# A change to a kernel

A Trainium2 kernel in raw Bass for eight cores. Each change is traced through the code before it is run; then its result is given, and at the end why.

## The inputs

From the reference program:

~~~python
D_MODEL = 1024
BATCH = 8
SEQ = 2048
DEPTH = 1
DEC_BATCH = 128
DEC_SEQ = 1
PAST_LEN = 16384
PAGE_SIZE = 128
POOL_WINDOWS = (2, 4, 8, 16)
N_POOL_GROUPS = len(POOL_WINDOWS)
POOL_WIDTH = D_MODEL // 2
POOL_GROUP = POOL_WIDTH // N_POOL_GROUPS
POOL_STATE = max(POOL_WINDOWS) - 1
GMLP_WIDTH = D_MODEL // 2
N_GMLP_GROUPS = 4
GMLP_GROUP = GMLP_WIDTH // N_GMLP_GROUPS
CHUNK = 128
D_FF = -(-8 * D_MODEL // (3 * 256)) * 256
IN_WIDTH = POOL_WIDTH + 2 * GMLP_WIDTH + 2 * D_MODEL
EPS = 1e-6
kernel_name = "pool_gmlp_gated_hybrid_step"
def setup_inputs(seed: int = 0) -> dict:
    key = jax.random.key(seed)
    ks = jax.random.split(key, 20)
    f32 = jnp.float32
    def nrm(k, shape, scale):
        return jax.random.normal(k, shape, f32) * scale
    def gain(k, shape):
        return 1.0 + 0.02 * jax.random.normal(k, shape, f32)
    return {
        "x_prompt": nrm(ks[0], (BATCH, SEQ, D_MODEL), 1.0),
        "x_sample": nrm(ks[1], (DEC_BATCH, DEC_SEQ, D_MODEL), 1.0),
        "state_pool": nrm(ks[2], (DEPTH, DEC_BATCH, POOL_STATE, POOL_WIDTH), 1.0),
        "w_in": nrm(ks[3], (DEPTH, D_MODEL, IN_WIDTH), D_MODEL ** -0.5),
        "g_mix": gain(ks[4], (DEPTH, D_MODEL)),
        "w_pool": nrm(ks[5], (DEPTH, N_POOL_GROUPS, POOL_GROUP, POOL_GROUP), POOL_GROUP ** -0.5),
        "s_pool": gain(ks[6], (DEPTH, POOL_WIDTH)),
        "w_s": nrm(ks[7], (DEPTH, N_GMLP_GROUPS, CHUNK, CHUNK), CHUNK ** -0.5),
        "b_s": gain(ks[8], (DEPTH, N_GMLP_GROUPS, CHUNK)),
        "g_v": gain(ks[9], (DEPTH, GMLP_WIDTH)),
        "w_pool_out": nrm(ks[10], (DEPTH, POOL_WIDTH, D_MODEL), POOL_WIDTH ** -0.5),
        "w_gmlp_out": nrm(ks[11], (DEPTH, GMLP_WIDTH, D_MODEL), GMLP_WIDTH ** -0.5),
        "w_out": nrm(ks[12], (DEPTH, D_MODEL, D_MODEL), D_MODEL ** -0.5),
        "g_ffn": gain(ks[13], (DEPTH, D_MODEL)),
        "w_gate": nrm(ks[14], (DEPTH, D_MODEL, D_FF), D_MODEL ** -0.5),
        "w_up": nrm(ks[15], (DEPTH, D_MODEL, D_FF), D_MODEL ** -0.5),
        "w_down": nrm(ks[16], (DEPTH, D_FF, D_MODEL), D_FF ** -0.5),
        "g_final": gain(ks[17], (D_MODEL,)),
    }
~~~

## The kernel

This version passes the check below. Parts that the changes do not touch are left out, as marked.

~~~python
import numpy as np
from contextlib import ExitStack
import concourse.bass as bass
import concourse.mybir as mybir
from concourse.bass_utils import run_bass_kernel_spmd
F32 = mybir.dt.float32
BF16 = mybir.dt.bfloat16
AF = mybir.ActivationFunctionType
ALU = mybir.AluOpType
D = 1024
DFF = 2816
NF = DFF // 128
SEQ = 2048
NSMP = 16
NCORES = 8
TPS = 1024
NSUP = SEQ // TPS
TW = TPS + NSMP
EPS = 1e-6
NBANK = 8
NU = 22
UE = 1024
NFT = 6
NHB = 3
NCOL = 96
UNITS = {'v': 4, 'a': 4, 'u': 4, 'po': 4, 'e': 20, 'wo': 8, 'h': 44, 'd': 22}
# ... lines 27 to 31 left out
NUNIT = _n
class Sig:
    def __init__(self, handle, step):
        self.handle = handle
        self.step = step
        self.n = 0
        self.at = {}
    def up(self, key):
        self.n += self.step
        self.at[key] = self.n
        return self.handle, self.step
class Still:
    def __getattr__(self, name):
        return lambda *a, **k: self
class Eng:
    def __init__(self, e, counting):
        self.e = e
        self.counting = counting
        self.past = {}
    def wait_ge(self, sig, key):
        v = sig.at.get(key, 0) if self.counting else sig.at[key]
        if self.past.get(sig, 0) < v:
            self.past[sig] = v
            if not self.counting:
                self.e.wait_ge(sig.handle, v)
def build_nc():
    nc = bass.Bass("TRN2", target_bir_lowering=False)
    def din(name, shape):
        return nc.dram_tensor(name, list(shape), F32, kind="ExternalInput").ap()
    def dout(name, shape):
        return nc.dram_tensor(name, list(shape), F32, kind="ExternalOutput").ap()
# ... lines 63 to 88 left out
    with es:
        def sb(name, shape, dt):
            return es.enter_context(nc.sbuf_tensor(name, list(shape), dt))
        def ps(name, shape, dt):
            return es.enter_context(nc.psum_tensor(name, list(shape), dt))
# ... lines 94 to 96 left out
        AB = sb("AB", [128, 4 * 528], F32)
# ... lines 98 to 103 left out
        MP = sb("MP", [128, 4, D], BF16)
# ... lines 105 to 145 left out
        PS = [ps("ps%d" % i, [128, 512], F32) for i in range(NBANK)]
        PSB = [p[:, :].bitcast(BF16).rearrange("p (k t) -> p k t", k=8) for p in PS]
        sigs = []
        def signal(name, step=1):
            sig = Sig(es.enter_context(nc.semaphore(name)), step)
            sigs.append(sig)
            return sig
# ... lines 153 to 200 left out
        landed_w = [signal("landed_w%d" % i, 16) for i in range(NU)]
        landed_x = [signal("landed_x%d" % i, 16) for i in range(9)]
        landed_xs = [signal("landed_xs%d" % i, 16) for i in range(4)]
        landed_c = {n: signal("landed_" + n, 16) for n in (
# ... lines 205 to 208 left out
        def unit(s, what, i=0):
            if s == 0:
                return UNIT0[what] + i
            return NUNIT + UNIT0[what] + i - (UNITS['po'] if UNIT0[what] > UNIT0['po'] else 0)
        NFETCH = 2 * NUNIT - UNITS['po']
        def unit_source(n):
            m = n if n < NUNIT else n - NUNIT
            return m if n < NUNIT or m < UNIT0['po'] else m + UNITS['po']
        def unit_view(s, what, i, k):
            return ring[:, unit(s, what, i) % NU, :].rearrange("p (k m) -> p k m", k=k)
        def tiles(s):
            return [(i, 128, i * 128) for i in range(8)] + ([(8, NSMP, TPS)] if s == 1 else [])
        def chunks(s):
            if s == 1:
                return [(0, 384, [0, 1, 2]), (384, 384, [3, 4, 5]), (768, 256 + NSMP, [6, 7, 8])]
            return [(0, 512, [0, 1, 2, 3]), (512, 512, [4, 5, 6, 7])]
        def chunk_of(s, t):
            return next(i for i, c in enumerate(chunks(s)) if t in c[2])
        def rows(t):
            return 128 if t < 8 else NSMP
        def wo_order(s):
            ts = tiles(s)
            return ts if s == 0 else ts[:3] + ts[8:] + ts[3:8]
        def down_order(s):
            ts = tiles(s)
            if s == 0:
                return [(h, t) for h in (0, 1) for t in ts]
            return [(0, t) for t in ts[:6] + ts[8:] + ts[6:8]] + [(1, t) for t in ts[8:] + ts[:8]]
        def gate_order(s):
            return [(s, d, ci) for q in range(4) for ci in range(len(chunks(s))) for d in (2 * q, 2 * q + 1)]
        def ffn_order(s):
            groups = [(0, 1, 2, 3)] + [(f, f + 1) for f in range(4, NF, 2)]
            return [(f, ci) for fs in groups for ci in range(len(chunks(s))) for f in fs]
        LASTC = {0: 1, 1: 2}
        def norm_src(key):
            kind, s, t = key
            return xstage[t % 4] if kind == 'm' and s == 1 and t < 8 else xbuf[:rows(t), t, :]
# ... lines 246 to 252 left out
        def col(key):
            k = cols.setdefault(key, len(cols))
            assert k < NCOL
            return slice(k, k + 1)
        def hb_slot(key):
            return hb_of.setdefault(key, len(hb_of) % NHB)
        def ft_slot(key):
            return ft_of.setdefault(key, len(ft_of) % NFT)
        def ps_of(key):
            return PS[bank_of.get(key, 0)]
        def psb_of(key):
            return PSB[bank_of.get(key, 0)]
        def a_buffer(q, g):
            return AB[:, g * 528:(g + 1) * 528] if q < 2 else AB[:, (g % 2) * 1056:(g % 2) * 1056 + 1040]
        def seg_chunks(q):
            return [(0, q)] if q < 2 else [(1, ci) for ci in range(3)]
        def pe_program(pe):
            nbank = [0]
            def bank(key, sig, of):
                b = nbank[0] % NBANK
                nbank[0] += 1
                bank_of[key] = b
                if b in bank_read:
                    pe.wait_ge(*bank_read[b])
                bank_read[b] = (sig, of)
                return b
            def weights(s, what, i, k):
                n = unit(s, what, i)
                pe.wait_ge(landed_w[n % NU], n)
                return unit_view(s, what, i, k)
            bank_read.clear()
            def transposes(key):
                r = rows(key[2])
                b = bank(('tr',) + key, act_hT, key)
                pe.wait_ge(dve_h, key)
                ins = None
                for kc in range(8):
                    ins = pe.e.transpose(out=PSB[b][:, kc, :r], in_=hb[:r, hb_slot(key), kc * 128:(kc + 1) * 128],
                                         identity=ident_b[:r, :r])
                ins.then_inc(*pe_tr.up(key))
            def v_piece(s, t, i):
                if i == 0:
                    bank(('v', s, t), act_gv, (s, t))
                    pe.wait_ge(act_hT, ('m', s, t))
                w = weights(s, 'v', i, 2)
                for k in (0, 1):
                    ins = pe.e.matmul(out=ps_of(('v', s, t))[:, :], lhsT=hT[:, 2 * i + k, t * 128:(t + 1) * 128],
                                      rhs=w[:, k, :], start=(i + k == 0), stop=(2 * i + k == 7))
                if i == 3:
                    ins.then_inc(*pe_v.up((s, t)))
                unit_read[unit(s, 'v', i)] = (pe_v, (s, t))
# ... lines 304 to 313 left out
            def a_piece(s, g, ci, i):
                c0, W, tl = chunks(s)[ci]
                k = (s, g, ci)
                if i == 0:
                    b = bank(('a',) + k, act_a, k if 8 not in tl else (g, 's'))
                    for t in tl:
                        pe.wait_ge(act_hT, ('m', s, t))
                w = weights(s, 'a', i, 2)
                for kk in (0, 1):
                    ins = pe.e.matmul(out=ps_of(('a',) + k)[:, :W], lhsT=w[:, kk, g * 128:(g + 1) * 128],
                                      rhs=hT[:, 2 * i + kk, c0:c0 + W], start=(i + kk == 0), stop=(2 * i + kk == 7))
                if i == 3:
                    ins.then_inc(*pe_a.up(k))
                unit_read[unit(s, 'a', i)] = (pe_a, k)
# ... lines 328 to 353 left out
            def pool_matrix(g):
                pe.wait_ge(dve_c, 'wp')
                w = weights(0, 'po', g, 2)
                for h in (0, 1):
                    b = bank(('mf', g, h), act_mf, (g, h))
                    pe.e.matmul(out=PS[b][:, :], lhsT=wpT_b[:, g, :], rhs=w[:, h, :], start=True, stop=True) \
                        .then_inc(*pe_mf.up((g, h)))
                unit_read[unit(0, 'po', g)] = (pe_mf, (g, 1))
            def npp_rows(g):
                b = bank(('np', g), act_np, g)
                for ci in range(3):
                    pe.wait_ge(act_a, (1, g, ci))
                pe.e.transpose(out=PS[b][:15, 0:128], in_=a_buffer(2, g)[:, TPS + 1:TPS + 16],
                               identity=ident_f[:, :]).then_inc(*pe_np.up(g))
            def smp_sums(g):
                b = bank(('smp', g), dve_smp, g)
                pe.wait_ge(landed_c['stb0'], 0)
                pe.wait_ge(landed_c['stb1'], 0)
                pe.wait_ge(landed_c['sel'], 0)
                for i in (0, 1):
                    ins = pe.e.matmul(out=PS[b][:, 0:NSMP], lhsT=stb[:, i, g * 128:(g + 1) * 128], rhs=sel[:, i, g, :],
                                      start=(i == 0), stop=(i == 1))
                ins.then_inc(*pe_smp.up(g))
# ... lines 377 to 422 left out
                    b = bank(('wo',) + key, dve_xo, key)
                    for d in range(8):
                        pe.wait_ge(dve_m, (s, d, chunk_of(s, t)))
                        w = weights(s, 'wo', 4 * half + d // 2, 2)
                        if t < 8:
                            ins = pe.e.matmul(out=PS[b][:r, :], lhsT=mergedT[:, d, c0:c0 + r], rhs=w[:, d % 2, :],
                                              start=(d == 0), stop=(d == 7))
                        else:
                            ins = pe.e.matmul(out=PS[b][32 * (d % 4):32 * (d % 4) + r, :],
                                              lhsT=mergedT[:, d, c0:c0 + r], rhs=w[:, d % 2, :], start=(d < 4),
                                              stop=(d >= 4), skip_group_check=True, tile_position=(0, 32 * (d % 4)))
                        unit_read[unit(s, 'wo', 4 * half + d // 2)] = (pe_wo, key)
                    ins.then_inc(*pe_wo.up(key))
            def ffn_pair(s, f, ci):
                c0, W, tl = chunks(s)[ci]
                j, o, key = f // 2, (f % 2) * 128, (s, f, ci)
                b = bank(('fg',) + key, act_si, key)
                for t in tl:
                    pe.wait_ge(act_hT, ('f', s, t))
                for i in (0, 1):
                    w = weights(s, 'h', 4 * j + i, 4)
                    for kk in range(4):
                        ins = pe.e.matmul(out=PS[b][:, :W], lhsT=w[:, kk, o:o + 128], rhs=hT[:, 4 * i + kk, c0:c0 + W],
                                          start=(i + kk == 0), stop=(i + kk == 4))
                    unit_read[unit(s, 'h', 4 * j + i)] = (pe_fg, key)
                ins.then_inc(*pe_fg.up(key))
                b = bank(('fu',) + key, dve_ac, key)
                for i in (0, 1):
                    w = weights(s, 'h', 4 * j + 2 + i, 4)
                    for kk in range(4):
                        ins = pe.e.matmul(out=PS[b][:, :W], lhsT=w[:, kk, o:o + 128], rhs=hT[:, 4 * i + kk, c0:c0 + W],
                                          start=(i + kk == 0), stop=(i + kk == 4))
                    unit_read[unit(s, 'h', 4 * j + 2 + i)] = (pe_fu, key)
                ins.then_inc(*pe_fu.up(key))
            def down(s, half, t, r, c0, last):
                key = (s, half, t)
                b = bank(('dn',) + key, dve_xd, key)
                for f in range(NF):
                    pe.wait_ge(dve_ac, (s, f, chunk_of(s, t)))
                    w = weights(s, 'd', 11 * half + f // 2, 2)
                    if t < 8:
                        ins = pe.e.matmul(out=PS[b][:r, :], lhsT=actT[:, f, c0:c0 + r], rhs=w[:, f % 2, :],
                                          start=(f == 0), stop=(f == NF - 1))
                    else:
                        ins = pe.e.matmul(out=PS[b][32 * (f % 4):32 * (f % 4) + r, :], lhsT=actT[:, f, c0:c0 + r],
                                          rhs=w[:, f % 2, :], start=(f < 4), stop=(f >= NF - 4), skip_group_check=True,
                                          tile_position=(0, 32 * (f % 4)))
                    if last and f % 2 == 1 and f < NF - 1:
                        ins.then_inc(*pe_du.up((s, half, f // 2)))
                        unit_read[unit(s, 'd', 11 * half + f // 2)] = (pe_du, (s, half, f // 2))
                ins.then_inc(*pe_dn.up(key))
                if last:
                    unit_read[unit(s, 'd', 11 * half + 10)] = (pe_dn, key)
            pe.wait_ge(dve_c, 'ones')
            pe.wait_ge(landed_c['grow'], 0)
            for h in (0, 1):
                b = bank(('bc', h), dve_c, ('gA', h))
                pe.e.matmul(out=PS[b][:, :], lhsT=ones[0:1, :], rhs=gfin[0:1, h * 512:(h + 1) * 512], start=True,
                            stop=True).then_inc(*pe_bc.up(h))
            pe.wait_ge(dve_c, 'ident')
            for t in range(6):
                transposes(('m', 0, t))
            for i in range(4):
                for t in range(4):
                    v_piece(0, t, i)
                if i == 1:
                    transposes(('m', 0, 6))
            for t in range(4, 8):
                if t == 7:
                    transposes(('m', 0, 7))
                for i in range(4):
                    v_piece(0, t, i)
            for i in range(4):
                for g in range(4):
                    a_piece(0, g, 0, i)
            for g in range(4):
                for i in range(4):
                    a_piece(0, g, 1, i)
            for i in range(4):
                for g in range(4):
                    u_piece(0, g, 0, i)
            for g in range(4):
                spatial(0, g, 0)
            for g in range(4):
                for i in range(4):
                    u_piece(0, g, 1, i)
                spatial(0, g, 1)
            for g in range(4):
                pool_matrix(g)
            for s in range(NSUP):
                if s == 1:
                    for t in range(8):
                        for i in range(4):
                            v_piece(1, t, i)
                    v_decode()
                    for g in range(4):
                        for ci in range(3):
                            for i in range(4):
                                a_piece(1, g, ci, i)
                        smp_sums(g)
                        if g > 0:
                            npp_rows(g - 1)
                    for ci in range(3):
                        for g in range(4):
                            for i in range(4):
                                u_piece(1, g, ci, i)
                            if (ci, g) == (0, 0):
                                b = bank(('nps',), act_np, 'nps')
                                for gg in range(4):
                                    pe.wait_ge(act_a, (gg, 's'))
                                    ins = pe.e.transpose(out=PS[b][:NSMP, gg * 128:(gg + 1) * 128], in_=aTs[:, gg, :],
                                                         identity=ident_f[:, :])
                                ins.then_inc(*pe_np.up('nps'))
                                npp_rows(3)
                            spatial(1, g, ci)
                order = gate_order(s)
                gates(order[0])
                gates(order[1])
                for i, k in enumerate(order):
                    products(k)
                    if i + 2 < len(order):
                        gates(order[i + 2])
                ts = wo_order(s)
                fo = ffn_order(s)
                n = len(ts)
                for i, (t, r, c0) in enumerate(ts):
                    w_out_tile(s, t, r, c0)
                    if i >= 2:
                        transposes(('f', s, ts[i - 2][0]))
                ffn_pair(s, *fo[0])
                transposes(('f', s, ts[n - 2][0]))
                ffn_pair(s, *fo[1])
                transposes(('f', s, ts[n - 1][0]))
                for f, ci in fo[2:]:
                    ffn_pair(s, f, ci)
                for i, (half, (t, r, c0)) in enumerate(down_order(s)):
# ... lines 559 to 561 left out
        def act_program(act):
# ... lines 563 to 566 left out
            def norm_square(key):
                r = rows(key[2])
                hi = hb_slot(key)
                if hi in hb_pe:
                    act.wait_ge(pe_tr, hb_pe[hi])
                hb_pe[hi] = key
                act.wait_ge(dve_c, 'ss')
                act.e.activation(out=hb[:r, hi, :], in_=norm_src(key), func=AF.Square, accum_out=ss[:r, col(key)]) \
                    .then_inc(*act_sq.up(key))
            def y_square(s, half, t):
                key = ('y', s, half, t)
                r = rows(t)
                ji = njunk[0] % 2
                njunk[0] += 1
                if ji in junk_of:
                    act.wait_ge(act_sq, junk_of[ji])
                junk_of[ji] = key
                act.wait_ge(dve_xd, (s, half, t))
                act.e.activation(out=junk[:r, ji, :], in_=xbuf[:r, t, half * 512:(half + 1) * 512], func=AF.Square,
                                 accum_out=ss[:r, col(key)]).then_inc(*act_sq.up(key))
            def hT_copy(key):
                kind, s, t = key
                r = rows(t)
                act.wait_ge(pe_tr, key)
                if kind == 'f':
                    act.wait_ge(pe_gb, (s, 7, LASTC[s]))
                if kind == 'm' and s == 1:
                    act.wait_ge(pe_fu, (0, NF - 1, LASTC[0]))
                act.e.activation(out=hT[:, :, t * 128:t * 128 + r], in_=psb_of(('tr',) + key)[:, :, :r], func=AF.Copy) \
                    .then_inc(*act_hT.up(key))
            def ft_take(key, sig, of):
                fi = ft_slot(key)
                if fi in ft_read:
                    act.wait_ge(*ft_read[fi])
                    ft_wait[key] = ft_read[fi]
                ft_read[fi] = (sig, of)
                return fi
            def v_tile(s, t):
                key = ('v', s, t)
                r = rows(t)
                fi = ft_take(key, dve_v, (s, t) if t < 8 else 'out')
                if t < 8:
                    act.wait_ge(pe_v, (s, t))
                    act.e.activation(out=ft[:, fi, :], in_=ps_of(key)[:, :], func=AF.Gelu_apprx_tanh) \
                        .then_inc(*act_gv.up((s, t)))
                else:
                    act.wait_ge(dve_vd, ('v', 3))
                    act.e.activation(out=ft[:r, fi, :], in_=ft[:r, fi, :], func=AF.Gelu_apprx_tanh) \
                        .then_inc(*act_gv.up((s, t)))
                act.wait_ge(act_gv, (s, t))
                act.wait_ge(dve_c, 'ss')
                if s == 1:
                    act.wait_ge(pe_dn, (0, 1, 7))
                act.e.activation(out=vtok[:r, t, :], in_=ft[:r, fi, :], func=AF.Square, accum_out=ss[:r, col(key)]) \
                    .then_inc(*act_sq.up(key))
            def a_copy(s, g, ci):
                c0, W, tl = chunks(s)[ci]
                act.wait_ge(pe_a, (s, g, ci))
                if s == 0:
                    if ci == 1:
                        act.wait_ge(dve_halo, (0, g))
                    act.e.activation(out=a_buffer(ci, g)[:, 16:528], in_=ps_of(('a', s, g, ci))[:, :], func=AF.Copy) \
                        .then_inc(*act_a.up((s, g, ci)))
                    return
                if g >= 2:
                    act.wait_ge(dve_pool, (2, g - 2))
                    act.wait_ge(pe_np, g - 2)
                else:
                    act.wait_ge(dve_halo, (1, 3))
                    act.wait_ge(dve_h, ('m', 1, 7))
                Wp = min(W, TPS - c0)
                act.e.activation(out=a_buffer(2, g)[:, 16 + c0:16 + c0 + Wp], in_=ps_of(('a', s, g, ci))[:, :Wp],
                                 func=AF.Copy).then_inc(*act_a.up((s, g, ci)))
                if Wp < W:
                    act.e.activation(out=aTs[:, g, :], in_=ps_of(('a', s, g, ci))[:, Wp:W], func=AF.Copy) \
                        .then_inc(*act_a.up((g, 's')))
            def u_gelu(s, g, ci):
                W = chunks(s)[ci][1]
                key = ('u', s, g, ci)
                fi = ft_take(key, dve_sg, (g, 's2') if 8 in chunks(s)[ci][2] else (s, g, ci))
                act.wait_ge(pe_u, (s, g, ci))
                act.e.activation(out=ft[:, fi, :W], in_=ps_of(key)[:, :W], func=AF.Gelu_apprx_tanh) \
                    .then_inc(*act_gu.up((s, g, ci)))
            def npp_copy(g):
                act.wait_ge(pe_np, g)
                act.e.activation(out=nppbuf[:15, g * 128:(g + 1) * 128], in_=ps_of(('np', g))[:15, 0:128],
                                 func=AF.Copy).then_inc(*act_np.up(g))
            act.e.dma_start(out=gfin[0:1, :], in_=g_mix[0:1, :]).then_inc(*landed_c['grow'].up(0))
            act.e.dma_start(out=ident_f[:, :], in_=c_ident[:, :]).then_inc(*landed_c['ident'].up(0))
            def x_square(t):
                act.wait_ge(landed_x[t], 0)
                norm_square(('m', 0, t))
            x_square(0)
            x_square(1)
            x_square(2)
            hT_copy(('m', 0, 0))
            x_square(3)
            hT_copy(('m', 0, 1))
            x_square(4)
            hT_copy(('m', 0, 2))
            x_square(5)
            hT_copy(('m', 0, 3))
            hT_copy(('m', 0, 4))
            hT_copy(('m', 0, 5))
            x_square(6)
            hT_copy(('m', 0, 6))
            v_tile(0, 0)
            v_tile(0, 1)
            x_square(7)
            v_tile(0, 2)
            v_tile(0, 3)
            v_tile(0, 4)
            hT_copy(('m', 0, 7))
            for t in range(5, 8):
                v_tile(0, t)
            for ci in (0, 1):
                for g in range(4):
                    a_copy(0, g, ci)
            for ci in (0, 1):
                for g in range(4):
                    u_gelu(0, g, ci)
            for g in range(4):
                for h in (0, 1):
                    act.wait_ge(pe_mf, (g, h))
                    act.e.activation(out=MP[:, g, h * 512:(h + 1) * 512], in_=ps_of(('mf', g, h))[:, :],
                                     func=AF.Copy).then_inc(*act_mf.up((g, h)))
            for s in range(NSUP):
                if s == 1:
                    for t in range(9):
                        v_tile(1, t)
                    for g in range(4):
                        for ci in range(3):
                            a_copy(1, g, ci)
                        if g > 0:
                            npp_copy(g - 1)
                    for ci in range(3):
                        for g in range(4):
                            u_gelu(1, g, ci)
                            if (ci, g) == (0, 0):
                                act.wait_ge(pe_np, 'nps')
                                act.e.activation(out=npsbuf[:NSMP, :], in_=ps_of(('nps',))[:NSMP, :], func=AF.Copy) \
                                    .then_inc(*act_np.up('nps'))
                                npp_copy(3)
                for k in gate_order(s):
                    W = chunks(s)[k[2]][1]
                    fi = ft_take(('ga',) + k, dve_m, k)
                    act.wait_ge(pe_ga, k)
                    act.e.activation(out=ft[:, fi, :W], in_=ps_of(('ga',) + k)[:, :W], func=AF.Sigmoid) \
                        .then_inc(*act_ga.up(k))
                    fi = ft_take(('gb',) + k, dve_m, k)
                    act.wait_ge(pe_gb, k)
                    act.e.activation(out=ft[:, fi, :W], in_=ps_of(('gb',) + k)[:, :W], func=AF.Sigmoid) \
                        .then_inc(*act_gb.up(k))
                def silu(f, ci):
                    W = chunks(s)[ci][1]
                    key = ('f', s, f, ci)
                    fi = ft_take(key, dve_ac, (s, f, ci))
                    act.wait_ge(pe_fg, (s, f, ci))
                    act.e.activation(out=ft[:, fi, :W], in_=ps_of(('fg', s, f, ci))[:, :W], func=AF.Silu) \
                        .then_inc(*act_si.up((s, f, ci)))
                ts = wo_order(s)
                n = len(ts)
                for i, (t, r, c0) in enumerate(ts):
                    act.wait_ge(dve_xo, (s, t, 1))
                    norm_square(('f', s, t))
                    if i >= 2:
                        hT_copy(('f', s, ts[i - 2][0]))
                fo = ffn_order(s)
                silu(*fo[0])
                hT_copy(('f', s, ts[n - 2][0]))
                silu(*fo[1])
                hT_copy(('f', s, ts[n - 1][0]))
                for f, ci in fo[2:]:
                    silu(f, ci)
                do = down_order(s)
                for i in range(len(do) + 1):
                    if s == 0 and i < 9:
                        if i < 8:
                            act.wait_ge(landed_xs[i % 4], i)
                        else:
                            act.wait_ge(landed_x[8], 0)
                        norm_square(('m', 1, i))
                    if i >= 1:
                        y_square(s, do[i - 1][0], do[i - 1][1][0])
                    if s == 0 and 1 <= i <= 9:
                        hT_copy(('m', 1, i - 1))
        def dve_program(dve):
            hb_pe = {}
            def mean(key, r, width):
                dve.wait_ge(act_sq, key)
                dve.e.tensor_scalar(out=ms[:r, col(key)], in0=ss[:r, col(key)], scalar1=1.0 / width, scalar2=EPS,
                                    op0=ALU.mult, op1=ALU.add).then_inc(*dve_ms.up(key))
            def normed(key):
                kind, s, t = key
                r = rows(t)
                dve.wait_ge(pool_rs, key)
                if key[:2] == ('m', 0):
                    dve.wait_ge(dve_c, ('gA', 1))
                else:
                    dve.wait_ge(landed_c['gA'], {('f', 0): 1, ('m', 1): 2, ('f', 1): 3}[key[:2]])
                dve.e.scalar_tensor_tensor(out=hb[:r, hb_slot(key), :], in0=norm_src(key), scalar=rs[:r, col(key)],
                                           in1=gA[:r, :], op0=ALU.mult, op1=ALU.mult).then_inc(*dve_h.up(key))
            def v_tile(s, t):
                key = ('v', s, t)
                r = rows(t)
                fi = ft_slot(key)
                mean(key, r, 512)
                dve.wait_ge(pool_rs, key)
                if t < 8:
                    dve.e.tensor_scalar(out=vtok[:, t, :], in0=ft[:, fi, :], scalar1=rs[:, col(key)], scalar2=None,
                                        op0=ALU.mult).then_inc(*dve_v.up((s, t)))
                    return
                dve.wait_ge(landed_c['gv16'], 0)
                dve.e.scalar_tensor_tensor(out=vout[:, :], in0=ft[:r, fi, :], scalar=rs[:r, col(key)],
                                           in1=gv16[:, :], op0=ALU.mult, op1=ALU.mult).then_inc(*dve_v.up('out'))
                dve.wait_ge(dve_v, 'out')
                dve.e.tensor_copy(out=vtok[:r, 8, :], in_=vout[:, :]).then_inc(*dve_v.up((s, 8)))
# ... lines 784 to 794 left out
            def window(q, g):
                w = 2 ** (g + 1)
                A = a_buffer(q, g)
                L = 512 if q < 2 else TPS
# ... lines 799 to 852 left out
            def smp(g):
                w = 2 ** (g + 1)
                dve.wait_ge(pe_smp, g)
                dve.wait_ge(act_a, (g, 's'))
                dve.e.scalar_tensor_tensor(out=pooled[:, g, TPS:TW], in0=aTs[:, g, :], scalar=(1.0 / w - 1.0),
                                           in1=ps_of(('smp', g))[:, 0:NSMP], op0=ALU.mult, op1=ALU.add) \
                    .then_inc(*dve_smp.up(g))
# ... lines 860 to 877 left out
                if 8 in tl:
                    dve.wait_ge(pe_sp, (g, 's'))
                    dve.wait_ge(landed_c['w00'], 0)
                    dve.wait_ge(landed_c['b0'], 0)
                    if g:
                        dve.wait_ge(dve_sg, (g - 1, 's2'))
                    dve.e.tensor_scalar(out=stmp[:, :], in0=psb_of(('vd', g))[:, 0, :NSMP],
                                        scalar1=w00rep[:, g:g + 1], scalar2=b0rep[:, g:g + 1],
                                        op0=ALU.mult, op1=ALU.add).then_inc(*dve_sg.up((g, 's1')))
                    dve.wait_ge(dve_sg, (g, 's1'))
                    dve.e.tensor_tensor(out=sgT[:, g, TPS:TW], in0=stmp[:, :], in1=ft[:, fi, Wp:W],
                                        op=ALU.mult).then_inc(*dve_sg.up((g, 's2')))
            def residual(sig, name, key):
                s, t, half = (key[0], key[1], key[2]) if name == 'wo' else (key[0], key[2], key[1])
                r = rows(t)
                xh = xbuf[:r, t, half * 512:(half + 1) * 512]
                bS = ps_of((name,) + key)
                if t < 8:
                    dve.e.tensor_tensor(out=xh, in0=xh, in1=bS[:r, :], op=ALU.add).then_inc(*sig.up(key))
                    return
                for j in range(3):
                    dve.e.tensor_tensor(out=xh, in0=xh, in1=bS[32 * j:32 * j + r, :], op=ALU.add) \
                        .then_inc(*dve_vd.up((name, half, j)))
                    dve.wait_ge(dve_vd, (name, half, j))
                dve.e.tensor_tensor(out=xh, in0=xh, in1=bS[96:96 + r, :], op=ALU.add).then_inc(*sig.up(key))
            def y_mean(s, half, t):
                key = ('y', s, half, t)
                r = rows(t)
                if half == 0:
                    mean(key, r, D)
                    return
                dve.wait_ge(act_sq, key)
                dve.wait_ge(dve_ms, ('y', s, 0, t))
                dve.e.tensor_scalar(out=ms[:r, col(key)], in0=ss[:r, col(key)], scalar1=1.0 / D,
                                    scalar2=ms[:r, col(('y', s, 0, t))], op0=ALU.mult, op1=ALU.add) \
                    .then_inc(*dve_ms.up(key))
            def y_out(s, t):
                r = rows(t)
                rc = rs[:r, col(('y', s, 1, t))]
                dve.wait_ge(pool_rs, ('y', s, 1, t))
                dve.wait_ge(landed_c['gfin'], 0)
                if (s, t) == (1, 7):
                    for h in (0, 1):
                        xh = xbuf[:r, t, h * 512:(h + 1) * 512]
                        dve.e.scalar_tensor_tensor(out=xh, in0=xh, scalar=rc, in1=gfin[:r, h * 512:(h + 1) * 512],
                                                   op0=ALU.mult, op1=ALU.mult).then_inc(*dve_y.up((s, t, h)))
                    return
                dve.e.scalar_tensor_tensor(out=xbuf[:r, t, :], in0=xbuf[:r, t, :], scalar=rc, in1=gfin[:r, :],
                                           op0=ALU.mult, op1=ALU.mult).then_inc(*dve_y.up((s, t)))
            dve.e.memset(ones[:, :], 1.0).then_inc(*dve_c.up('ones'))
            dve.e.memset(ss[:, :], 0.0).then_inc(*dve_c.up('ss'))
            dve.e.memset(mhalf[:, :], -0.5).then_inc(*dve_c.up('mhalf'))
            for g in range(4):
                dve.e.memset(a_buffer(0, g)[:, 0:16], 0.0).then_inc(*dve_ab.up((0, g)))
            for h in (0, 1):
                dve.wait_ge(pe_bc, h)
                dve.e.tensor_copy(out=gA[:, h * 512:(h + 1) * 512], in_=ps_of(('bc', h))[:, :]) \
                    .then_inc(*dve_c.up(('gA', h)))
            dve.wait_ge(landed_c['ident'], 0)
            dve.e.tensor_copy(out=ident_b[:, :], in_=ident_f[:, :]).then_inc(*dve_c.up('ident'))
            for t in range(8):
                mean(('m', 0, t), 128, D)
                normed(('m', 0, t))
            for t in range(8):
                v_tile(0, t)
            dve.wait_ge(landed_c['ws'], 0)
            dve.wait_ge(landed_c['mask'], 0)
            dve.e.tensor_tensor(out=wsT[:, :, :], in0=wsT_f.rearrange("p (g i) -> p g i", g=4),
                                in1=mask_f.rearrange("p (o i) -> p o i", o=1).to_broadcast([128, 4, 128]),
                                op=ALU.mult).then_inc(*dve_c.up('wsT'))
            for g in range(4):
                for _ in window(0, g):
                    pass
            dve.wait_ge(landed_c['wp'], 0)
            dve.wait_ge(landed_c['sp'], 0)
            for g in range(4):
                dve.e.tensor_scalar(out=wpT_b[:, g, :], in0=wpT_f[:, g * 128:(g + 1) * 128], scalar1=spT[:, g:g + 1],
                                    scalar2=None, op0=ALU.mult).then_inc(*dve_c.up('wp'))
            for g in range(4):
                for _ in window(1, g):
                    pass
                gated(0, g, 0)
            for g in range(4):
                gated(0, g, 1)
            for s in range(NSUP):
                if s == 1:
                    for t in range(8):
                        v_tile(1, t)
                    v_decode_sum()
                    late = None
                    for g in range(4):
                        if g >= 2:
                            dve.wait_ge(dve_pool, (2, g - 2))
                            dve.wait_ge(pe_np, g - 2)
                        else:
                            dve.wait_ge(dve_halo, (1, 3))
                        dve.e.tensor_copy(out=a_buffer(2, g)[:, 0:16], in_=halo[:, g, :]).then_inc(*dve_ab.up((2, g)))
                        if g == 0:
                            v_tile(1, 8)
                        if g < 3:
                            for _ in window(2, g):
                                pass
                            smp(g)
                        else:
                            late = window(2, 3)
                    for ci in range(3):
                        for g in range(4):
                            gated(1, g, ci)
                            next(late, None)
                            if (ci, g) == (0, 1):
                                smp(3)
                    for _ in late:
                        pass
                for k in gate_order(s):
                    c0, W, tl = chunks(s)[k[2]]
                    fa, fb = ft_slot(('ga',) + k), ft_slot(('gb',) + k)
                    dve.wait_ge(act_ga, k)
                    dve.wait_ge(pe_p, k)
                    dve.e.tensor_tensor(out=ft[:, fa, :W], in0=ft[:, fa, :W], in1=ps_of(('p',) + k)[:, :W],
                                        op=ALU.mult).then_inc(*dve_p.up(k))
                    dve.wait_ge(act_gb, k)
                    dve.wait_ge(pe_q, k)
                    dve.e.tensor_tensor(out=ft[:, fb, :W], in0=ft[:, fb, :W], in1=ps_of(('q',) + k)[:, :W],
                                        op=ALU.mult).then_inc(*dve_q.up(k))
# ... lines 1002 to 1008 left out
                            dve.wait_ge(stored_o['nps1'], 0)
                            dve.wait_ge(stored_o['npp'], 0)
                    dve.e.tensor_tensor(out=mergedT[:, k[1], c0:c0 + W], in0=ft[:, fa, :W], in1=ft[:, fb, :W],
                                        op=ALU.add).then_inc(*dve_m.up(k))
                ts = wo_order(s)
                n = len(ts)
                for i in range(n + 2):
                    if i < n:
                        t = ts[i][0]
                        for half in (0, 1):
                            dve.wait_ge(landed_x[t], s if t < 8 else 0)
                            dve.wait_ge(pe_wo, (s, t, half))
                            residual(dve_xo, 'wo', (s, t, half))
                    if 1 <= i <= n:
                        normed(('f', s, ts[i - 1][0]))
                    if i < n:
                        mean(('f', s, ts[i][0]), ts[i][1], D)
                for f, ci in ffn_order(s):
                    c0, W, tl = chunks(s)[ci]
                    dve.wait_ge(pe_fu, (s, f, ci))
                    dve.wait_ge(act_si, (s, f, ci))
                    if f == 0:
                        dve.wait_ge(pe_wo, (s, 7, 1))
                    dve.e.tensor_tensor(out=actT[:, f, c0:c0 + W], in0=ft[:, ft_slot(('f', s, f, ci)), :W],
                                        in1=ps_of(('fu', s, f, ci))[:, :W], op=ALU.mult).then_inc(*dve_ac.up((s, f, ci)))
                do = down_order(s)
                for i in range(len(do) + 1):
                    if s == 0 and i < 9:
                        mean(('m', 1, i), rows(i), D)
                    if i < len(do):
                        half, (t, r, c0) = do[i]
                        dve.wait_ge(pe_dn, (s, half, t))
                        dve.wait_ge(dve_xo, (s, t, half))
                        residual(dve_xd, 'dn', (s, half, t))
                    if s == 0 and i < 9:
                        normed(('m', 1, i))
                    if i >= 1:
                        half, (t, r, c0) = do[i - 1]
                        y_mean(s, half, t)
                        if half == 1:
                            y_out(s, t)
        def pool_program(pool):
            nfetch = [0]
            def rstd(key):
                r = rows(key[-1])
                pool.wait_ge(dve_ms, key)
                pool.wait_ge(dve_c, 'mhalf')
                pool.e.tensor_tensor(out=rs[:r, col(key)], in0=ms[:r, col(key)], in1=mhalf[:r, 0:1], op=ALU.pow) \
                    .then_inc(*pool_rs.up(key))
            def fetch(count):
                for _ in range(count):
                    n = nfetch[0]
                    if n == NFETCH:
                        return
                    nfetch[0] += 1
                    if n >= NU:
                        pool.wait_ge(*unit_read.get(n - NU, (pe_v, (0, 0))))
                    pool.e.dma_start(out=ring[:, n % NU, :], in_=wpack[unit_source(n), :, :]) \
                        .then_inc(*landed_w[n % NU].up(n))
            rstd(('m', 0, 0))
            rstd(('m', 0, 1))
            pool.wait_ge(landed_x[3], 0)
            rstd(('m', 0, 2))
            fetch(1)
            rstd(('m', 0, 3))
            fetch(1)
            rstd(('m', 0, 4))
            fetch(1)
            rstd(('m', 0, 5))
            fetch(3)
            rstd(('m', 0, 6))
            fetch(2)
            rstd(('m', 0, 7))
            fetch(2)
            for t in range(8):
                rstd(('v', 0, t))
                fetch(1)
            fetch(NU - nfetch[0])
            for s in range(NSUP):
                if s == 0:
                    fetch(UNITS['v'] + UNITS['a'] + UNITS['u'] + UNITS['po'])
                else:
                    for t in range(8):
                        rstd(('v', 1, t))
                    fetch(UNITS['v'])
                    rstd(('v', 1, 8))
                    fetch(UNITS['a'] + UNITS['u'])
                fetch(UNITS['e'])
                for t, r, c0 in wo_order(s):
                    rstd(('f', s, t))
                fetch(UNITS['wo'] + UNITS['h'])
                for i, (half, (t, r, c0)) in enumerate(down_order(s)):
                    if s == 0 and i < 9:
                        rstd(('m', 1, i))
                    if half == 1:
                        rstd(('y', s, 1, t))
                        if s == 0:
                            fetch(3 if i < 11 else 1)
                fetch(UNITS['d'] - 14)
        def sp_program(sp):
            def xload(s, t):
                src = xp[s * TPS + t * 128:s * TPS + (t + 1) * 128, :] if t < 8 else xs[:, :]
                sp.e.dma_start(out=xbuf[:rows(t), t, :], in_=src).then_inc(*landed_x[t].up(s))
            def stage(t):
                sp.e.dma_start(out=xstage[t % 4], in_=xp[TPS + t * 128:TPS + (t + 1) * 128, :]) \
                    .then_inc(*landed_xs[t % 4].up(t))
            def landed(what, i):
                n = unit(0, what, i)
                sp.wait_ge(landed_w[n % NU], n)
            for t in range(6):
                xload(0, t)
            landed('v', 0)
            xload(0, 6)
            landed('v', 1)
            xload(0, 7)
            landed('a', 0)
            sp.e.dma_start(out=invcnt[:, :, :], in_=c_invcnt.rearrange("p (g t) -> p g t", g=4)) \
                .then_inc(*landed_c['invcnt'].up(0))
            sp.e.dma_start(out=wsT_f, in_=w_sT[:, :]).then_inc(*landed_c['ws'].up(0))
            sp.e.dma_start(out=mask_f, in_=c_mask[:, :]).then_inc(*landed_c['mask'].up(0))
            with nc.allow_non_contiguous_dma(reason="tiny constant"):
                sp.e.dma_start(out=spT[:, :], in_=s_col[:, :]).then_inc(*landed_c['sp'].up(0))
                sp.e.dma_start(out=gvc[:, :], in_=gv_c[:, :]).then_inc(*landed_c['gvc'].up(0))
            landed('u', 0)
            sp.e.dma_start(out=bs_rep[:, :, :].rearrange("p g i -> p (g i)"),
                           in_=b_s[0:1, :].partition_broadcast(128)).then_inc(*landed_c['bs'].up(0))
            sp.e.dma_start(out=wpT_f, in_=w_pT[:, :]).then_inc(*landed_c['wp'].up(0))
            landed('po', 3)
            sp.wait_ge(dve_h, ('m', 0, 7))
            sp.e.dma_start(out=gA[:, :], in_=g_ffn[0:1, :].partition_broadcast(128)).then_inc(*landed_c['gA'].up(1))
            xload(0, 8)
            sp.wait_ge(pe_bc, 1)
            sp.e.dma_start(out=gfin[:, :], in_=g_fin[0:1, :].partition_broadcast(128)).then_inc(*landed_c['gfin'].up(0))
            with nc.allow_non_contiguous_dma(reason="tiny constant"):
                sp.e.dma_start(out=w00rep[:, :], in_=w_00[0:1, :].partition_broadcast(128)) \
                    .then_inc(*landed_c['w00'].up(0))
                sp.e.dma_start(out=b0rep[:, :], in_=b_0[0:1, :].partition_broadcast(128)) \
                    .then_inc(*landed_c['b0'].up(0))
            sp.e.dma_start(out=sel[:, :, :, :], in_=c_sel.rearrange("p (h g t) -> p h g t", h=2, g=4)) \
                .then_inc(*landed_c['sel'].up(0))
            sp.e.dma_start(out=stb[:, 0, :], in_=stp[0:120, :]).then_inc(*landed_c['stb0'].up(0))
            sp.e.dma_start(out=stb[:, 1, :], in_=stp[120:240, :]).then_inc(*landed_c['stb1'].up(0))
            sp.e.dma_start(out=nps[:, 0:14, :], in_=st3[:, 1:15, :]).then_inc(*stored_o['nps0'].up(0))
            sp.wait_ge(dve_halo, (1, 3))
            for t in range(4):
                stage(t)
            sp.wait_ge(dve_h, ('f', 0, 7))
            sp.e.dma_start(out=gA[:, :], in_=g_mix[0:1, :].partition_broadcast(128)).then_inc(*landed_c['gA'].up(2))
            for t in range(4, 8):
                sp.wait_ge(dve_h, ('m', 1, t - 4))
                stage(t)
            sp.wait_ge(dve_h, ('m', 1, 8))
            sp.e.dma_start(out=gA[:, :], in_=g_ffn[0:1, :].partition_broadcast(128)).then_inc(*landed_c['gA'].up(3))
            for t in range(9):
                if t < 8:
                    sp.wait_ge(dve_y, (0, t))
                    sp.e.dma_start(out=yp[t * 128:(t + 1) * 128, :], in_=xbuf[:, t, :]) \
                        .then_inc(*stored_y[t].up((0, t)))
                if t > 0:
                    sp.wait_ge(stored_y[t - 1], (0, t - 1))
                    xload(1, t - 1)
            sp.wait_ge(pe_dn, (0, 1, 7))
            sp.e.dma_start(out=gv16, in_=g_v[0:1, :].partition_broadcast(NSMP)).then_inc(*landed_c['gv16'].up(0))
            sp.wait_ge(dve_v, 'out')
            sp.e.dma_start(out=nvs[:, :], in_=vout).then_inc(*stored_o['nvs'].up(0))
            sp.wait_ge(act_np, 'nps')
            sp.e.dma_start(out=nps[:, 14, :], in_=npsbuf[:NSMP, :]).then_inc(*stored_o['nps1'].up(0))
            sp.wait_ge(act_np, 3)
            sp.e.dma_start(out=npp[:, :], in_=nppbuf[:15, :]).then_inc(*stored_o['npp'].up(0))
            sp.wait_ge(dve_y, (1, 8))
            sp.e.dma_start(out=ys[:, :], in_=xbuf[:NSMP, 8, :]).then_inc(*stored_y[8].up((1, 8)))
            for t in range(7):
                sp.wait_ge(dve_y, (1, t))
                sp.e.dma_start(out=yp[TPS + t * 128:TPS + (t + 1) * 128, :], in_=xbuf[:, t, :]) \
                    .then_inc(*stored_y[t].up((1, t)))
            for h in (0, 1):
# ... lines 1185 to 1203 left out
                def _(e):
                    sp_program(Eng(e, False))
                @block.gpsimd
                def _(e):
                    pool_program(Eng(e, False))
                @block.scalar
                def _(e):
                    act_program(Eng(e, False))
                @block.vector
                def _(e):
                    dve_program(Eng(e, False))
                @block.tensor
                def _(e):
                    pe_program(Eng(e, False))
# ... lines 1218 to 1234 left out
    def rows(w, k0, nk, c0, m):
        w = w[k0 * 128:(k0 + nk) * 128, c0:c0 + m].reshape(nk, 128, m)
        return w.transpose(1, 0, 2).reshape(128, nk * m)
# ... lines 1238 to 1253 left out
_NC_CACHE = {}
# ... lines 1255 to 1292 left out
~~~

## The check

Each version is built for the chip and then run in the instruction-level simulator with its race detector on. The run must end, and the outputs must be finite and agree with the reference within bounds. A version can fail by a data race, a semaphore race, a deadlock, NaN or inf, wrong values, a read of memory that it has not written, or a refusal by the build. The simulator fills memory that was never written with NaN and refuses most reads of bytes that still belong to an earlier tile.

## Change 1, to the kernel above

~~~diff
--- before.py
+++ after.py
@@ -480,21 +480,22 @@
                 pe.e.matmul(out=PS[b][:, :], lhsT=ones[0:1, :], rhs=gfin[0:1, h * 512:(h + 1) * 512], start=True,
                             stop=True).then_inc(*pe_bc.up(h))
             pe.wait_ge(dve_c, 'ident')
-            for t in range(6):
+            for t in range(4):
                 transposes(('m', 0, t))
             for i in range(4):
                 for t in range(4):
                     v_piece(0, t, i)
-                if i == 1:
-                    transposes(('m', 0, 6))
-            for t in range(4, 8):
-                if t == 7:
-                    transposes(('m', 0, 7))
-                for i in range(4):
-                    v_piece(0, t, i)
             for i in range(4):
                 for g in range(4):
                     a_piece(0, g, 0, i)
+                if i < 2:
+                    transposes(('m', 0, 4 + i))
+                    for k in range(4):
+                        v_piece(0, 4 + i, k)
+            for t in (6, 7):
+                transposes(('m', 0, t))
+                for k in range(4):
+                    v_piece(0, t, k)
             for g in range(4):
                 for i in range(4):
                     a_piece(0, g, 1, i)
@@ -662,26 +663,23 @@
             hT_copy(('m', 0, 0))
             x_square(3)
             hT_copy(('m', 0, 1))
+            hT_copy(('m', 0, 2))
+            hT_copy(('m', 0, 3))
             x_square(4)
-            hT_copy(('m', 0, 2))
+            for t in range(4):
+                v_tile(0, t)
             x_square(5)
-            hT_copy(('m', 0, 3))
-            hT_copy(('m', 0, 4))
-            hT_copy(('m', 0, 5))
             x_square(6)
-            hT_copy(('m', 0, 6))
-            v_tile(0, 0)
-            v_tile(0, 1)
-            x_square(7)
-            v_tile(0, 2)
-            v_tile(0, 3)
-            v_tile(0, 4)
-            hT_copy(('m', 0, 7))
-            for t in range(5, 8):
+            for t in range(4, 8):
+                hT_copy(('m', 0, t))
+                if t == 4:
+                    x_square(7)
                 v_tile(0, t)
-            for ci in (0, 1):
-                for g in range(4):
-                    a_copy(0, g, ci)
+                if t == 5:
+                    for g in range(4):
+                        a_copy(0, g, 0)
+            for g in range(4):
+                a_copy(0, g, 1)
             for ci in (0, 1):
                 for g in range(4):
                     u_gelu(0, g, ci)
@@ -935,10 +933,17 @@
                     .then_inc(*dve_c.up(('gA', h)))
             dve.wait_ge(landed_c['ident'], 0)
             dve.e.tensor_copy(out=ident_b[:, :], in_=ident_f[:, :]).then_inc(*dve_c.up('ident'))
-            for t in range(8):
+            for t in range(4):
                 mean(('m', 0, t), 128, D)
                 normed(('m', 0, t))
-            for t in range(8):
+            mean(('m', 0, 4), 128, D)
+            normed(('m', 0, 4))
+            for t in range(4):
+                v_tile(0, t)
+                if t < 3:
+                    mean(('m', 0, 5 + t), 128, D)
+                    normed(('m', 0, 5 + t))
+            for t in range(4, 8):
                 v_tile(0, t)
             dve.wait_ge(landed_c['ws'], 0)
             dve.wait_ge(landed_c['mask'], 0)
@@ -1066,21 +1071,21 @@
                     pool.e.dma_start(out=ring[:, n % NU, :], in_=wpack[unit_source(n), :, :]) \
                         .then_inc(*landed_w[n % NU].up(n))
             rstd(('m', 0, 0))
+            fetch(1)
             rstd(('m', 0, 1))
-            pool.wait_ge(landed_x[3], 0)
+            fetch(1)
             rstd(('m', 0, 2))
             fetch(1)
             rstd(('m', 0, 3))
-            fetch(1)
+            fetch(4)
             rstd(('m', 0, 4))
             fetch(1)
-            rstd(('m', 0, 5))
-            fetch(3)
-            rstd(('m', 0, 6))
-            fetch(2)
-            rstd(('m', 0, 7))
-            fetch(2)
-            for t in range(8):
+            for t in range(4):
+                rstd(('v', 0, t))
+                if t < 3:
+                    rstd(('m', 0, 5 + t))
+                fetch(1)
+            for t in range(4, 8):
                 rstd(('v', 0, t))
                 fetch(1)
             fetch(NU - nfetch[0])
@@ -1115,13 +1120,17 @@
             def landed(what, i):
                 n = unit(0, what, i)
                 sp.wait_ge(landed_w[n % NU], n)
-            for t in range(6):
+            for t in range(4):
                 xload(0, t)
-            landed('v', 0)
+            landed('v', 1)
+            xload(0, 4)
+            landed('v', 2)
+            xload(0, 5)
+            landed('v', 3)
             xload(0, 6)
-            landed('v', 1)
+            landed('a', 0)
             xload(0, 7)
-            landed('a', 0)
+            landed('a', 1)
             sp.e.dma_start(out=invcnt[:, :, :], in_=c_invcnt.rearrange("p (g t) -> p g t", g=4)) \
                 .then_inc(*landed_c['invcnt'].up(0))
             sp.e.dma_start(out=wsT_f, in_=w_sT[:, :]).then_inc(*landed_c['ws'].up(0))
~~~

### Trace

1. Diff in order.
   - PE: the first transposes shrink from six to four. The ci=0 `a_piece` work moves ahead of v tiles 4..7, with tiles 4 and 5 interleaved. This changes PSUM bank assignment.
   - ACT: the `x_square`, `hT_copy`, `v_tile` and `a_copy(0, g, 0)` order changes (hb, ft, hT, AB).
   - DVE: mean/normed for m5..m7 are interleaved with `v_tile(0, 0..2)`.
   - Pool: fetches start earlier, rstd order follows DVE, and the wait on `landed_x[3]` goes.
   - SP: x4..x7 loads are gated on v1, v2, v3, a0. The constants follow a1.

2. PSUM banks, with `nbank` counted by hand.
   - bc 0,1 take banks 0,1. tr m0..m3 take 2..5. v0..v3 at i=0 take 6,7,0,1. a(g,0) at i=0 take 2,3,4,5, each waiting on `act_hT` m0..m3.
   - tr m4 takes 6 (waits `act_gv` (0,0)) and v4 takes 7 (`act_gv` (0,1)). After a i=1, tr m5 takes 0 (`act_gv` (0,2)) and v5 takes 1 (`act_gv` (0,3)).
   - tr m6 takes 2, v6 takes 3, tr m7 takes 4, v7 takes 5, waiting on `act_a` (0,0..3,0). a(g,1) take 6,7,0,1, waiting on `act_hT` m4, `act_gv` v4, `act_hT` m5, `act_gv` v5.

3. Could a transpose or a `start` clear an open group? The Trainium skill's PSUM page says a first matmul clears written bits over its whole bank in the quadrants it writes, and that 2-byte transposes clear likewise. While a(g,0) is open in banks 2..5, the intruders use 6,7,0,1. Bank 2 is reused by tr m6 only after `act_a` (0,0,0), which follows i=3. The groups stay apart.

4. Do later banks shift? Allocations before `u_piece` are 2+8+8+4+4 = 26 in both versions, so the next bank is 2 either way. Its new previous readers are entered by `bank_read[b] = (sig, of)`, so the waits follow the new order.

5. hb slots. Keys are first named in t order on every engine, so m0..m7 keep slots 0,1,2,0,1,2,0,1. `norm_square` waits on `pe_tr` for the slot's earlier key: x3 on m0, x4 on m1, x5 on m2, x6 on m3, x7 on m4. In ACT's list x7 stands after `hT_copy(m4)`, which itself waits for `pe_tr` m4, so it adds no block. DVE's overwrite follows ACT's square through `act_sq`, `dve_ms`, `pool_rs`.

6. ft slots. v0..v5 take 0..5, v6 takes 0 (waits `dve_v` (0,0)), v7 takes 1 (waits `dve_v` (0,1)). DVE calls `ft_slot` with the same keys, so names agree. DVE's read of each v slot is ordered after ACT's square by `act_sq`, because `mean` waits for it and `pool_rs` follows. ACT's gelu-to-square step keeps its own `act.wait_ge(act_gv, (s, t))`.

7. Is there a cycle at start-up? ACT runs sq0, sq1, sq2, then `hT_copy` m0, which needs tr m0, which needs `dve_h` m0: Pool's first rstd. x3 then needs `pe_tr` m0. `hT_copy` m3 needs normed m3, whose square is already issued. x4 needs `landed_x[4]`, and SP issues that after v1, fetched by Pool after rstd m1. No later x is needed.

8. Do fetch and SP gates close a loop? Pool's counts are 1,1,1,4,1: unit 0 after m0, 1 after m1, 2 after m2, 3..6 after m3, 7 after m4. The table lines are left out; the dict order and the code's offsets put v at 0..3 and a at 4..7. SP gates x4 on unit 1, x5 on 2, x6 on 3, x7 on 4, constants on 5: all fetched by the time m3 is done, independent of x4..x7. Unit 7 needs only m4. No loop.

9. The middle trip: PE after a i=0 waits for `dve_h` m4 and `act_gv` (0,0).
   - DVE issues normed m4 before any v tile, and ACT does x4 before `v_tile(0, 0)`. `v_tile` 0..3 need only `pe_v`, complete before any a piece.
   - m5: DVE passes v0 (square issued, Pool rstd v0 next in its list), then mean m5 needs x5, placed after `v_tile` 3 and needing `pe_tr` m2. Pool order is v0, m5, v1, m6, v2, m7, v3, the same as DVE's means.
   - mean m7 blocks DVE before v3. It needs x7, which needs tr m4. PE reaches tr m4 with `dve_h` m4 long done. Progress continues.

10. The last trips. ACT reaches a_copy ci=0 after `v_tile(0, 5)`; PE finishes a i=2,3 right after v5 and then waits for `act_a` (0,0,0). ACT's next is `hT_copy` m6, which needs tr m6, with `dve_h` m6 already reachable. v6's bank needs `act_a` (0,1,0), issued with the others. `hT_copy` m7 follows `v_tile` 6, and PE issues tr m7 after v6. a(g,1) then waits for `act_hT` m4..m7, all issued.

11. a_copy ci=1 waits on `dve_halo` (0,g). DVE reaches window 0 after v4..v7, needing ACT's v7, which precedes a_copy ci=1. The halo write itself sits in the left-out part of `window`. The early ci=0 copy writes columns 16..527, while the memsets write 0..15, so these accesses are disjoint; nothing earlier on the printed page uses AB.

12. Signal order. `Eng.wait_ge` skips a wait at or below one already taken, and values come from each producer's own program order. `pe_tr`, `act_hT`, `dve_h`, `pe_v`, `act_gv`, `dve_v` and `pe_a` still rise in key order. `act_sq`, `dve_ms` and `pool_rs` change order, with values assigned by `up`. Each rises from one engine, so no stray increment can meet a wait.

13. Ring reuse. Fetched before the fill: 8+4+4 = 16, then `fetch(NU - nfetch[0])` adds 6, reaching 22 as before (18+4). Fetch 22 waits on `unit_read` of unit 0, last set by v7's i=0 piece to `pe_v` (0,7): the last reader. The a units end at (0,3,1). Both follow without needing unit 22.

14. The removed Pool wait on `landed_x[3]` guarded no printed ring byte: the first 22 fetches write fresh slots. Readers of x3 still wait, ACT by `x_square`, DVE through `act_sq`. The earlier gA reload still waits for `dve_h` (m,0,7), the last normed reading the old gain. Where wsT_f and mask_f live is left out; their loads move later relative to the weights, from a0 to a1.

15. Weighing. No operand, shape or dtype changes. The riskiest new access is tr m4 in bank 6 while four a groups are open; `pe.wait_ge(*bank_read[b])` with `act_gv` (0,0) closes it, and the banks are disjoint. The second risk, DVE stalling at m7 ahead of v3, clears through x7 behind `hT_copy` m4. The forecast is a pass, with remaining doubt in the hidden aliases and unprinted helpers.

Verdict before the run: it passes the check (chance of passing: 92 in 100).

### Result

The version passed the check. It also gave the right result on a Trainium2 chip.

## Why change 1 passed

A near version deadlocked:

~~~text
DeadlockException: Deadlock detected!
simulate(): machine quiescent with 5 timeline(s) still parked — deadlock:
  Core 0: PE waits for ACT, ACT waits for PE.
  Core 0: PE is stuck at I-3299 (EventSemaphore, just before kernel.py:290): act_a (Sem121) is 0 and must be >= 1. ACT I-700 (Activation, kernel.py:624) would add 1, but comes 15 instructions after I-685, where ACT is stuck; 23 more instructions would add to it.
  Core 0: ACT is stuck at I-685 (EventSemaphore, just before kernel.py:591): pe_tr (Sem101) is 6 and must be >= 7. PE I-3308 (Matmult, kernel.py:290) would add 1, but comes 9 instructions after I-3299, where PE is stuck; 27 more instructions would add to it.
[cut]
~~~

From that version to this one:

~~~diff
--- before.py
+++ after.py
@@ -489,7 +489,12 @@
                 for g in range(4):
                     a_piece(0, g, 0, i)
-                transposes(('m', 0, 4 + i))
+                if i < 2:
+                    transposes(('m', 0, 4 + i))
+                    for k in range(4):
+                        v_piece(0, 4 + i, k)
+            for t in (6, 7):
+                transposes(('m', 0, t))
                 for k in range(4):
-                    v_piece(0, 4 + i, k)
+                    v_piece(0, t, k)
             for g in range(4):
                 for i in range(4):
@@ -671,7 +676,9 @@
                     x_square(7)
                 v_tile(0, t)
-            for ci in (0, 1):
-                for g in range(4):
-                    a_copy(0, g, ci)
+                if t == 5:
+                    for g in range(4):
+                        a_copy(0, g, 0)
+            for g in range(4):
+                a_copy(0, g, 1)
             for ci in (0, 1):
                 for g in range(4):
~~~

The place that broke in the near version is the seventh transpose, m6. Counting allocations (2 bc, 4 transposes, 4 v, 4 a, then m4, v4, m5, v5) gives m6 bank 2, which a(0,0,0) holds. `pe.wait_ge(*bank_read[b])` therefore waits for `act_a` (0,0,0), value 1. Its copy needs `pe_a`, raised only at `if i == 3`.

The near version transposed m6 inside the `for i in range(4)` loop at i = 2, and kept all `a_copy` calls after the v-tile loop. Its message fits: PE is parked just before the transpose with `act_a` 0, needing 1; ACT is parked in `hT_copy` with `pe_tr` 6, needing 7, and its copy I-700 comes 15 instructions later.

In this version `if i < 2` and the separate `for t in (6, 7)` let all four a groups finish first, and `if t == 5` puts `a_copy(0, g, 0)` before `hT_copy` of m6. By the code, either edit alone would still hang (not run): without the first, `pe_a` cannot rise; without the second, ACT waits for m6 before it frees bank 2. The rule is in the code: banks rotate over eight and each reuse waits for the previous reader. The pass in the simulator and the chip run are both given.

The trace in hindsight. The forecast was right. Steps 2, 3 and 10 decided it: m6 reuses bank 2, waits for `act_a` (0,0,0), and ACT reaches that copy after `v_tile(0, 5)`. Step 15 named m4 in bank 6 as the riskiest access; the near run shows that the place that broke was m6 in bank 2. Step 9 is loose in "need only `pe_v`": `v_tile` also names `dve_c` 'ss', which `norm_square` has already waited for, and `act_gv`, which its own gelu raises; neither needs further PE work, so the conclusion stands. The other counts hold: 26 allocations, fetches 8, 16, 22. The open doubts of steps 8, 11 and 14 (unit table, the halo write in `window`, where wsT_f and mask_f live) rested on left-out lines; the result shows that they caused no fault in this run.

To carry over. When transposes or other allocations are moved between open accumulation groups, recount the rotating banks and check that the engine freeing each reused bank reaches its copy before it waits on the new work, and that the group can finish first.
